# A change to a kernel

A Trainium2 kernel in raw Bass. Each change is traced through the code before it is run; then its result is given, and at the end why.

## The inputs

From the reference program:

~~~python
D_MODEL = 1024
BATCH = 1
SEQ = 512
DEPTH = 1
GRID_W = 64
CTX_LEN = 256
HEAD_DIM = 64
BRANCH_W = 256
N_BRANCH = 4
A_HQ = 4
A_HKV = 2
C_HQ = 4
C_HKV = 2
WINDOW = 128
Q_BLOCK = 128
F_GROUPS = 4
F_GROUP_W = 64
G_HEADS = 4
G_DK = 64
G_DV = 64
G_CHUNK = 32
N_EXPERTS = 16
N_GROUPS = 4
EXPERTS_PER_GROUP = N_EXPERTS // N_GROUPS
TOP_K = 2
D_EXPERT = 256
ROPE_THETA = 10000.0
EPS = 1e-6
MOD_CHUNKS = 6
IN_WIDTHS = (
    A_HQ * HEAD_DIM, A_HKV * HEAD_DIM, A_HKV * HEAD_DIM,
    F_GROUPS * F_GROUP_W,
    C_HQ * HEAD_DIM, C_HKV * HEAD_DIM, C_HKV * HEAD_DIM,
    G_HEADS * G_DK, G_HEADS * G_DK, G_HEADS * G_DK,
    G_HEADS * G_DV, G_HEADS * G_DV,
    N_BRANCH * D_MODEL,
)
IN_SPLITS = tuple(int(v) for v in np.cumsum(IN_WIDTHS)[:-1])
IN_COLS = int(sum(IN_WIDTHS))
kernel_name = 'hybrid_gated_branch_dit_trunk'
_drawn_inputs = setup_inputs
def setup_inputs(seed: int = 0) -> dict:
    key = jax.random.key(seed)
    ks = jax.random.split(key, 24)
    f32 = jnp.float32
    def nrm(k, shape, fan_in, gain=1.0):
        return jax.random.normal(k, shape, f32) * (gain * fan_in ** -0.5)
    def gain_vec(k, shape):
        return 1.0 + 0.05 * jax.random.normal(k, shape, f32)
    return {
        'x': jax.random.normal(ks[0], (BATCH, SEQ, D_MODEL), f32),
        'c': jax.random.normal(ks[1], (BATCH, D_MODEL), f32),
        'ctx': jax.random.normal(ks[2], (BATCH, CTX_LEN, D_MODEL), f32),
        'c_ctx': jax.random.normal(ks[3], (D_MODEL,), f32),
        'mod_w': nrm(ks[4], (DEPTH, D_MODEL, MOD_CHUNKS * D_MODEL), D_MODEL, 0.5),
        'mod_b': 0.01 * jax.random.normal(ks[5], (DEPTH, MOD_CHUNKS * D_MODEL), f32),
        'norm1_g': gain_vec(ks[6], (DEPTH, D_MODEL)),
        'norm2_g': gain_vec(ks[7], (DEPTH, D_MODEL)),
        'w_in': nrm(ks[8], (DEPTH, D_MODEL, IN_COLS), D_MODEL),
        'qnorm_a': gain_vec(ks[9], (DEPTH, HEAD_DIM)),
        'knorm_a': gain_vec(ks[10], (DEPTH, HEAD_DIM)),
        'qnorm_c': gain_vec(ks[11], (DEPTH, HEAD_DIM)),
        'knorm_c': gain_vec(ks[12], (DEPTH, HEAD_DIM)),
        'sink_c': 0.5 * jax.random.normal(ks[13], (DEPTH, C_HQ), f32),
        'hgrn_lb_logits': 0.5 * jax.random.normal(ks[14], (2, DEPTH, G_HEADS * G_DK), f32),
        'hgrn_onorm_g': gain_vec(ks[15], (DEPTH, G_DV)),
        'w_branch': nrm(ks[16], (DEPTH, N_BRANCH, BRANCH_W, D_MODEL), BRANCH_W),
        'w_out': nrm(ks[17], (DEPTH, D_MODEL, D_MODEL), D_MODEL),
        'router_w': nrm(ks[18], (D_MODEL, N_EXPERTS), D_MODEL),
        'router_b': 0.01 * jax.random.normal(ks[19], (N_EXPERTS,), f32),
        'moe_w1': nrm(ks[20], (DEPTH, N_EXPERTS, D_MODEL, D_EXPERT), D_MODEL),
        'moe_w3': nrm(ks[21], (DEPTH, N_EXPERTS, D_MODEL, D_EXPERT), D_MODEL),
        'moe_w2': nrm(ks[22], (DEPTH, N_EXPERTS, D_EXPERT, D_MODEL), D_EXPERT),
    }
def setup_inputs(seed=0):
    import zlib
    import numpy as np
    out = dict(_drawn_inputs(seed))
    spreads = {}
    factors = {'ctx': 3.568,
     'qnorm_a': 7.944,
     'knorm_a': 8.0,
     'qnorm_c': 7.936,
     'knorm_c': 7.038,
     'sink_c': 8.0,
     'hgrn_onorm_g': 4.815}
    for name, (base, spread) in spreads.items():
        noise = np.random.default_rng([zlib.crc32(name.encode()), seed]).standard_normal(out[name].shape)
        drawn = base * np.exp(spread * noise) if base else spread * noise
        out[name] = jnp.asarray(drawn.astype(out[name].dtype))
    for name, factor in factors.items():
        out[name] = (out[name] * factor).astype(out[name].dtype)
    return out
~~~

## The kernel

This version passes the check below. Parts that the changes do not touch are left out, as marked.

~~~python
from contextlib import ExitStack
import numpy as np
import concourse.bass as bass
from concourse import mybir
ALU = mybir.AluOpType
ACT = mybir.ActivationFunctionType
AX = mybir.AxisListType
F32 = mybir.dt.float32
P = 128
D = 1024
KD = D // P
SEQ, CTX = 512, 256
XT, CT = SEQ // P, CTX // P
NT = XT + CT
HD = 64
BW = 256
NB = 4
CH = 32
NCH = P // CH
NE, NG = 16, 4
FE = 256
EPS = 1e-6
SCALE = HD ** -0.5
NEG = -1e30
CW = 512
RING = 3
GRID_W = 64
TABLE = ["ident", "tri_fw", "tri_bw", "rem_fw", "rem_bw", "win_prev", "win_next"]
IND = len(TABLE) * P
LOW = IND + NCH
DFT = LOW + 16
TABW = DFT + 256
PROJ_ORDER = [3, 2, 4, 0, 1]
N_MOD01 = 4
N_PROJ = N_MOD01
N_GATE = N_PROJ + len(PROJ_ORDER)
N_MOD = N_GATE + 8
N_OUT = N_MOD + 8
N_LOADS = N_OUT + 2
def proj_groups():
    out = []
    for i, c in enumerate(PROJ_ORDER):
        n = N_PROJ + i
        if c == 1:
            out += [(n, c, "feat", ft) for ft in range(2)] + [(n, c, "tok", t) for t in range(XT)]
        else:
            out += [(n, c, "tok", t) for t in [4, 5, 0, 1, 2, 3]]
    return out
def attention_units():
    return [(0, h, t) for h in range(4) for t in range(XT)] + [(2, h, t) for h in range(4) for t in range(XT)]
def unit_keys(br, t):
    if br == 0:
        return list(range(NT)), 0
    return [4, 5] + list(range(max(0, t - 1), min(XT - 1, t + 1) + 1)), 256
def build(nc, A, out):
    ctx = ExitStack()
    with ctx:
        def sb(name, shape):
            return ctx.enter_context(nc.sbuf_tensor(name, shape, F32))
        def sem(name):
            return ctx.enter_context(nc.semaphore(name))
        tab = sb("tab", [P, TABW])
# ... lines 63 to 67 left out
        modc = sb("modc", [P, 48, 2])
        A1 = sb("A1", [P, KD, 2])
        A2 = sb("A2", [P, KD])
# ... lines 71 to 76 left out
        omlb = sb("omlb", [P, 512])
        rw = sb("rw", [P, KD, NE])
        stat = sb("stat", [P, 64])
        mhalf = sb("mhalf", [P, 12])
        edec = sb("edec", [P, NT, 4, NCH])
        gate = sb("gate", [P, XT, NE])
        arena = sb("arena", [P, 48400])
        def region(at, *shape):
            n = int(np.prod(shape))
            v = arena[:, at:at + n]
            if len(shape) == 1:
                return v
            names = "abcd"[:len(shape)]
            return v.rearrange(f"p ({' '.join(names)}) -> p {' '.join(names)}", **dict(zip(names, shape)))
        R_RING, R_HT, R_HC, R1 = 0, 12288, 16384, 18432
        R_YT, R_QK, R_V, R_G = 24576, 28672, 33280, 34816
# ... lines 93 to 108 left out
        H = region(R_G + 8704, 4, 18, HD)
# ... lines 110 to 124 left out
        PT = region(R_G + 8192, 2, 768)
# ... lines 126 to 130 left out
        m5bc = region(R1 + 5120, D)
        mcast = region(R_HC, KD, P)
        th = region(R_G, 2, SEQ)
        gtmp = region(R_G + 1024, 2, SEQ)
        xr = region(R_QK, XT, D)
        junk = region(R_G, D)
        xn2 = region(R_YT, XT, D)
        h2T = hT
        acc = region(R_YT, XT, D)
        WE = KD * FE
        wslot = [R_RING, R_RING + 3 * WE, R_G + 1088, R_G + 1088 + 3 * WE]
        w1 = [region(a, KD, FE) for a in wslot]
        w3 = [region(a + WE, KD, FE) for a in wslot]
        w2 = [region(a + 2 * WE, 2, D) for a in wslot]
        silu = region(R1, 2, SEQ)
        aT = region(R1 + 1024, 2, 2, SEQ)
        rt = region(R_HC, 2048)
        ps = ctx.enter_context(nc.psum_tensor("ps", [P, 8, 512], F32))
        def const(name):
            i = TABLE.index(name) * P
            return tab[:, i:i + P]
        ident = const("ident")
        rows_in, table_in, small_in = sem("rows_in"), sem("table_in"), sem("small_in")
        x_in = [sem(f"x_in{t}") for t in range(NT)]
        ring_in = [sem(f"ring_in{i}") for i in range(RING)]
        ring_used = sem("ring_used")
        dft_in, wb_in, xr_in, out_done = sem("dft_in"), sem("wb_in"), sem("xr_in"), sem("out_done")
        moe_in = [sem(f"moe_in{q}") for q in range(4)]
        moe_used = sem("moe_used")
        rowsT, cols_ready, econd_ready, cond_ready = sem("rowsT"), sem("cols_ready"), sem("econd_ready"), sem("cond_ready")
        a1_ready, ssq_done, xn_done = sem("a1_ready"), sem("ssq_done"), sem("xn_done")
        xT_done, cT_done, hT_x, hT_c = sem("xT_done"), sem("cT_done"), sem("hT_x"), sem("hT_c")
        pj_mm, pj_done, qk_zero = sem("pj_mm"), sem("pj_done"), sem("qk_zero")
        lb_zero, lb_exp, dve_step, act_step, pool_step = sem("lb_zero"), sem("lb_exp"), sem("dve_step"), sem("act_step"), sem("pool_step")
        f_ready, log_ready, cum_done, ex_ready, kq_ready = sem("f_ready"), sem("log_ready"), sem("cum_done"), sem("ex_ready"), sem("kq_ready")
# ... lines 166 to 173 left out
        yT_mm, yT_ready = sem("yT_mm"), sem("yT_ready")
        gate_mm, th_ready, gm_ready, merged_add = sem("gate_mm"), sem("th_ready"), sem("gm_ready"), sem("merged_add")
        mod_ready, mcast_ready, mbc_mm, mbc_ready = sem("mod_ready"), sem("mcast_ready"), sem("mbc_mm"), sem("mbc_ready")
        wo_mm, wo_add, ssq2, xn2_done, x2T_mm, h2T_ready = (
            sem("wo_mm"), sem("wo_add"), sem("ssq2"), sem("xn2_done"), sem("x2T_mm"), sem("h2T_ready"))
        rt_mm, rt_exp, gate_ready = sem("rt_mm"), sem("rt_exp"), sem("gate_ready")
        h_mm, silu_ready, a_done, y_mm, acc_done = sem("h_mm"), sem("silu_ready"), sem("a_done"), sem("y_mm"), sem("acc_done")
        res_ready, root_ask, root_done = sem("res_ready"), sem("root_ask"), sem("root_done")
        groups = proj_groups()
        units = attention_units()
        NU = len(units)
        order1 = [4, 5, 0, 1, 2, 3]
        fw_tiles, bw_tiles = [4, 5, 0, 1, 2, 3], [5, 4, 3, 2, 1, 0]
        def last_group(chunk):
            return max(g for g, x in enumerate(groups) if x[1] == chunk) + 1
        def ring_value(n):
            return 16 * (n // RING + 1)
        def state_slot(i):
            return i - 7 if i >= 8 else (17 if i % 2 else 0)
        block = ctx.enter_context(nc.Block())
        @block.sync
        def _(sp):
            mw = A["mod_w"][0].rearrange("(k p) c -> p k c", p=P)
            wi = A["w_in"][0].rearrange("(k p) c -> p k c", p=P)
            wo = A["w_out"][0].rearrange("(k p) c -> p k c", p=P)
            def load(n):
                if n >= RING:
                    sp.wait_ge(ring_used, n - RING + 1)
                if n < N_MOD01:
                    src = mw[:, :, n * CW:(n + 1) * CW]
                elif n < N_GATE:
                    c = PROJ_ORDER[n - N_PROJ]
                    src = wi[:, :, c * CW:(c + 1) * CW]
                elif n < N_MOD:
                    c = len(PROJ_ORDER) + n - N_GATE
                    src = wi[:, :, c * CW:(c + 1) * CW]
                elif n < N_OUT:
                    c = N_MOD01 + n - N_MOD
                    src = mw[:, :, c * CW:(c + 1) * CW]
                else:
                    c = n - N_OUT
                    src = wo[:, :, c * CW:(c + 1) * CW]
                sp.dma_start(ring[:, n % RING], src).then_inc(ring_in[n % RING], 16)
            def rowview(a):
                return a.rearrange("(k p) -> k p", p=P)
# ... lines 219 to 222 left out
            sp.dma_start(rows[72:80, :], rowview(A["norm2_g"][0])).then_inc(rows_in, 16)
            sp.dma_start(tab[:, :], A["table"]).then_inc(table_in, 16)
            load(0)
            xs = A["x"][0].rearrange("(t p) d -> t p d", p=P)
            cs = A["ctx"][0].rearrange("(t p) d -> t p d", p=P)
            for t in range(NT):
                sp.dma_start(xin[:, t], xs[t] if t < XT else cs[t - XT]).then_inc(x_in[t], 16)
                if t == 2:
                    load(1)
# ... lines 232 to 245 left out
            sp.wait_ge(qkT_ready, 7)
            sp.dma_start(xr, A["x"][0].rearrange("(t p) d -> p t d", p=P)).then_inc(xr_in, 16)
            sp.wait_ge(yT_ready, 6)
            sp.dma_start(wb, A["w_branch"][0].rearrange("b (k p) c -> p b k c", p=P)).then_inc(wb_in, 16)
            for n in range(N_GATE + 2, N_LOADS):
                load(n)
            def load_expert(q, e):
                sp.dma_start(w1[q], A["moe_w1"][0, e].rearrange("(k p) f -> p k f", p=P)).then_inc(moe_in[q], 16)
                sp.dma_start(w3[q], A["moe_w3"][0, e].rearrange("(k p) f -> p k f", p=P)).then_inc(moe_in[q], 16)
                sp.dma_start(w2[q], A["moe_w2"][0, e].rearrange("(k p) d -> p k d", p=P)).then_inc(moe_in[q], 16)
            sp.wait_ge(gm_ready, 32)
            sp.wait_ge(ssq2, XT)
            load_expert(2, 2)
            load_expert(3, 3)
            sp.wait_ge(ring_used, N_LOADS)
            load_expert(0, 0)
            load_expert(1, 1)
            for e in range(4, NE):
                sp.wait_ge(moe_used, e - 3)
                load_expert(e % 4, e)
            os = out[0].rearrange("(t p) d -> t p d", p=P)
            for t in range(XT):
                sp.wait_ge(res_ready, t + 1)
                sp.dma_start(os[t], acc[:, t]).then_inc(out_done, 16)
            sp.wait_ge(out_done, 16 * XT)
        @block.tensor
        def _(pe):
            def mm(o, l, r, start, stop):
                return nc.tensor.matmul(o, l, r, start=start, stop=stop, skip_group_check=True)
            def turn(o, i, n=P):
                return nc.tensor.transpose(o, i, ident[0:n, 0:n])
            pe.wait_ge(table_in, 16)
            pe.wait_ge(rows_in, 80)
            turn(ps[:, 0, 0:80], rows[0:80, :], 80).then_inc(rowsT, 1)
            def mod_load(n, bank, ct0):
                pe.wait_ge(ring_in[n % RING], ring_value(n))
                for j in range(4):
                    ct = ct0 + j
                    for k in range(KD):
                        last = mm(ps[:, bank, 2 * ct:2 * ct + 2], ring[:, n % RING, k, j * P:(j + 1) * P],
                                  cond[:, k, :], k == 0, k == KD - 1)
                last.then_inc(ring_used, 1)
# ... lines 288 to 422 left out
            def scores(u):
# ... lines 424 to 428 left out
                S = ps[:, 2 * (u % 2):2 * (u % 2) + 2, :].rearrange("p b n -> p (b n)")
# ... lines 430 to 442 left out
            def turn_probs(u):
                br, h, t = units[u]
                tiles, _ = unit_keys(br, t)
                pe.wait_ge(p_ready, u + 1)
                if u >= 1:
                    pe.wait_ge(pt_act, u)
                    pe.wait_ge(pt_dve, u)
                for i in range(len(tiles)):
                    last = turn(ps[:, 4 + i // 4, (i % 4) * P:(i % 4 + 1) * P], Pr[:, u % 2, i * P:(i + 1) * P])
                last.then_inc(pt_mm, 1)
            def probs_v(u):
                br, h, t = units[u]
                tiles, _ = unit_keys(br, t)
                pe.wait_ge(pt_act, u + 1)
                pe.wait_ge(pt_dve, u + 1)
                if u >= 2:
                    pe.wait_ge(y_norm, u - 1)
                at = (P if br else 0) + (h // 2) * HD
                for i, kt in enumerate(tiles):
                    last = mm(ps[:, 6 + u % 2, 0:HD], PT[:, u % 2, i * P:(i + 1) * P], v[:, kt, at:at + HD],
                              i == 0, i == len(tiles) - 1)
                last.then_inc(pv_done, 1)
# ... lines 465 to 512 left out
            for half in range(2):
                n = N_OUT + half
                pe.wait_ge(ring_in[n % RING], ring_value(n))
                for t in range(XT):
# ... lines 517 to 521 left out
                    last.then_inc(wo_mm, 1)
                pe.wait_ge(wo_mm, XT * (half + 1))
                nc.tensor.sem_inc(ring_used, 1)
            pe.wait_ge(xn2_done, XT)
            for k in range(KD):
                if k >= 2:
                    pe.wait_ge(h2T_ready, k - 1)
                for t in range(XT):
                    last = turn(ps[:, 2 + k % 2, t * P:(t + 1) * P], xn2[:, t, k * P:(k + 1) * P])
                last.then_inc(x2T_mm, 1)
            pe.wait_ge(h2T_ready, KD)
            for t in range(XT):
                for k in range(KD):
                    last = mm(ps[:, 4, t * NE:(t + 1) * NE], h2T[:, k, t * P:(t + 1) * P], rw[:, k, :], k == 0, k == KD - 1)
            last.then_inc(rt_mm, 1)
            pe.wait_ge(rt_exp, 1)
            with pe.Fori(0, NE // 4) as i:
                for q in range(4):
                    pe.wait_ge(moe_in[q], 48 * i + 48)
                    for f in range(2):
                        pe.wait_ge(a_done, 8 * i + (2 * q + f + 1))
                        for w, bank in ((w1[q], f), (w3[q], 2 + f)):
                            for k in range(KD):
                                last = mm(ps[:, bank, :], w[:, k, f * P:(f + 1) * P], h2T[:, k, :], k == 0, k == KD - 1)
                        last.then_inc(h_mm, 1)
                    pe.wait_ge(a_done, 8 * i + (2 * q + 4))
                    for m in range(8):
                        t, half = m // 2, m % 2
                        pe.wait_ge(acc_done, 32 * i + (8 * q + m + 1))
                        for f in range(2):
                            last = mm(ps[:, 4 + m % 4, :], aT[:, q % 2, f, t * P:(t + 1) * P],
                                      w2[q][:, f, half * 512:(half + 1) * 512], f == 0, f == 1)
                        last.then_inc(y_mm, 1)
                    pe.wait_ge(y_mm, 32 * i + 8 * q + 8)
                    nc.tensor.sem_inc(moe_used, 1)
        @block.scalar
        def _(act):
            A_ = nc.scalar.activation
            for t in range(NT):
                act.wait_ge(x_in[t], 16)
                A_(gf[:, 0:2, :].rearrange("p a b -> p (a b)"), xin[:, t], ACT.Square,
                   accum_out=stat[:, t:t + 1]).then_inc(ssq_done, 1)
                act.wait_ge(ssq_done, t + 1)
            act.wait_ge(cols_ready, 1)
            A_(econd[:, :], cols[:, 0:16], ACT.Exp, scale=-1.0).then_inc(econd_ready, 1)
            act.wait_ge(a1_ready, 1)
            for k in range(KD):
                act.wait_ge(xT_done, k + 1)
                A_(hT[:, k, :], ps[:, 2 + k % 2, :], ACT.Identity, bias=modc[:, k, 0:1], scale=A1[:, k, 0:1]).then_inc(hT_x, 1)
            act.wait_ge(lb_zero, 1)
            A_(omlb[:, :], omlb[:, :], ACT.Exp).then_inc(lb_exp, 1)
            def copy(o, i):
                return A_(o, i, ACT.Copy)
# ... lines 575 to 577 left out
            for g, (n, c, kind, t) in enumerate(groups):
                act.wait_ge(pj_mm, g + 1)
                B = ps[:, 6 + g % 2, :]
                heads = lambda a, b: B[:, a:b].rearrange("p (h e) -> p h e", e=HD)
                def queries(first, B=B, t=t):
                    return copy(qk[:, t, first:first + 4, :].rearrange("p (a b) e -> p b a e", a=2),
                                B[:, 0:256].rearrange("p (b a e) -> p b a e", b=2, a=2))
# ... lines 585 to 636 left out
            for j in range(7):
                act.wait_ge(qkT_mm, j + 1)
                B = ps[:, 2 + j % 2, :]
# ... lines 640 to 646 left out
            def pt_copy(u):
                act.wait_ge(pt_mm, u + 1)
                if u >= 2:
                    act.wait_ge(pv_done, u - 1)
                copy(PT[:, u % 2, 0:512], ps[:, 4, :]).then_inc(pt_act, 1)
            for u, (br, h, t) in enumerate(units):
                tiles, lo = unit_keys(br, t)
                w = len(tiles) * P
                S = ps[:, 2 * (u % 2):2 * (u % 2) + 2, :].rearrange("p b n -> p (b n)")
# ... lines 656 to 672 left out
            for g in range(32):
                act.wait_ge(gate_mm, g + 1)
                if g >= 2:
                    act.wait_ge(gm_ready, g - 1)
                A_(th[:, g % 2, :], ps[:, g % 2, :], ACT.Tanh, scale=0.5).then_inc(th_ready, 1)
            for i in range(2):
                act.wait_ge(mbc_mm, i + 1)
                copy((m2bc, m5bc)[i], ps[:, 4:6, :].rearrange("p a b -> p (a b)")).then_inc(mbc_ready, 1)
            for t in range(XT):
                act.wait_ge(wo_add, XT + t + 1)
                if t:
                    act.wait_ge(ssq2, t)
                A_(junk, xr[:, t], ACT.Square, accum_out=stat[:, 32 + t:33 + t]).then_inc(ssq2, 1)
            for k in range(KD):
                act.wait_ge(x2T_mm, k + 1)
                A_(h2T[:, k, :], ps[:, 2 + k % 2, :], ACT.Identity, bias=modc[:, 3 * KD + k, 0:1], scale=A2[:, k:k + 1]).then_inc(h2T_ready, 1)
            act.wait_ge(rt_mm, 1)
            A_(rt[:, 0:64], ps[:, 4, 0:64], ACT.Exp, scale=-1.0).then_inc(rt_exp, 1)
            with act.Fori(0, NE // 4) as i:
                for q in range(4):
                    for f in range(2):
                        act.wait_ge(h_mm, 8 * i + (2 * q + f + 1))
                        act.wait_ge(a_done, 8 * i + (2 * q + f + 1))
                        A_(silu[:, f, :], ps[:, f, :], ACT.Silu).then_inc(silu_ready, 1)
        @block.vector
        def _(dve):
            V = nc.vector
            steps = [0]
            def link(ins):
                steps[0] += 1
                ins.then_inc(dve_step, 1)
                dve.wait_ge(dve_step, steps[0])
            roots = [0]
            def rsqrt(o, i, inv):
                V.tensor_scalar(o, i, inv, EPS, ALU.mult, ALU.add).then_inc(root_ask, 1)
                roots[0] += 1
                dve.wait_ge(root_done, roots[0])
# ... lines 710 to 719 left out
            for t in range(NT):
                dve.wait_ge(x_in[t], 16)
                V.tensor_scalar(xin[:, t], xin[:, t], stat[:, t:t + 1], None, ALU.mult).then_inc(xn_done, 1)
            dve.wait_ge(ring_used, N_MOD01)
            link(V.tensor_tensor(modc[:, 0:16, :], ps[:, 1, 0:32].rearrange("p (c s) -> p c s", s=2),
                                 cols[:, 16:32].unsqueeze(2).broadcast_to([P, 16, 2]), ALU.add))
            V.scalar_tensor_tensor(A1[:, :, :], modc[:, 8:16, :], 1.0, cols[:, 64:72].unsqueeze(2).broadcast_to([P, KD, 2]),
                                   ALU.add, ALU.mult).then_inc(a1_ready, 1)
            dve.wait_ge(a1_ready, 1)
            for k in range(KD):
                dve.wait_ge(cT_done, k + 1)
                V.tensor_scalar(hcT[:, k, :], ps[:, 4 + k % 2, 0:256], A1[:, k, 1:2], modc[:, k, 1:2], ALU.mult, ALU.add).then_inc(hT_c, 1)
            dve.wait_ge(small_in, 160)
            V.tensor_tensor(omlb[:, :], lb[:, :], lb[:, :], ALU.subtract).then_inc(lb_zero, 1)
# ... lines 734 to 740 left out
            def silu_of(x, e, groups_done):
                dve.wait_ge(pj_done, groups_done)
                link(V.tensor_scalar(e, e, 1.0, None, ALU.add))
                link(V.reciprocal(e, e))
                link(V.tensor_tensor(x, x, e, ALU.mult))
# ... lines 746 to 806 left out
            for t in range(NT):
                X = qk[:, t]
# ... lines 809 to 814 left out
            def pt_copy(u):
                br, h, t = units[u]
                w = len(unit_keys(br, t)[0]) * P
                dve.wait_ge(pt_mm, u + 1)
                if u >= 2:
                    dve.wait_ge(pv_done, u - 1)
                if w > 512:
                    V.tensor_copy(PT[:, u % 2, 512:w], ps[:, 5, 0:w - 512]).then_inc(pt_dve, 1)
                else:
                    V.sem_inc(pt_dve, 1)
            def normalise(u):
                br, h, t = units[u]
                b3 = 8 + 4 * (u % 4)
                dve.wait_ge(p_ready, u + 1)
                if br:
                    link(V.tensor_tensor(stat[:, b3 + 1:b3 + 2], stat[:, b3 + 1:b3 + 2], stat[:, b3 + 2:b3 + 3], ALU.add))
                link(V.reciprocal(stat[:, b3 + 3:b3 + 4], stat[:, b3 + 1:b3 + 2]))
                dve.wait_ge(pv_done, u + 1)
                V.tensor_scalar((yC if br else yA)[:, t, h * HD:(h + 1) * HD], ps[:, 6 + u % 2, 0:HD],
                                stat[:, b3 + 3:b3 + 4], None, ALU.mult).then_inc(y_norm, 1)
            for u, (br, h, t) in enumerate(units):
                tiles, lo = unit_keys(br, t)
                w = len(tiles) * P
                S = ps[:, 2 * (u % 2):2 * (u % 2) + 2, :].rearrange("p b n -> p (b n)")
# ... lines 839 to 870 left out
            for m in range(2 * XT):
# ... lines 872 to 876 left out
                link(V.tensor_tensor(gtmp[:, m % 2, :], ps[:, m % 2, :], m2bc[:, cut], ALU.mult))
                V.tensor_tensor(xr[:, t, cut], xr[:, t, cut], gtmp[:, m % 2, :], ALU.add).then_inc(wo_add, 1)
            dve.wait_ge(ssq2, XT)
            rsqrt(stat[:, 32:36], stat[:, 32:36], 1.0 / D)
            for t in range(XT):
                V.tensor_scalar(xn2[:, t], xr[:, t], stat[:, 32 + t:33 + t], None, ALU.mult).then_inc(xn2_done, 1)
            def rank(o, x, n, work):
                g, eqm = (rt[:, work + a * 256:work + a * 256 + n * 16].rearrange("p (n e j) -> p n e j", e=4, j=4) for a in range(2))
                xj = x.unsqueeze(2).broadcast_to([P, n, 4, 4])
                xe = x.unsqueeze(3).broadcast_to([P, n, 4, 4])
                low = tab[:, LOW:LOW + 16].rearrange("p (e j) -> p e j", e=4).unsqueeze(1).broadcast_to([P, n, 4, 4])
                V.tensor_tensor(g, xj, xe, ALU.is_gt)
                link(V.tensor_tensor(eqm, xj, xe, ALU.is_equal))
                link(V.tensor_tensor(eqm, eqm, low, ALU.mult))
                link(V.tensor_tensor(g, g, eqm, ALU.add))
                link(V.tensor_reduce(o, g, AX.X, ALU.add))
            dve.wait_ge(rt_exp, 1)
            sc, bi, sel = rt[:, 0:64], rt[:, 64:128], rt[:, 128:192]
            g16 = lambda a: a.rearrange("p (n e) -> p n e", e=4)
# ... lines 896 to 906 left out
            link(V.tensor_tensor(g16(sel), g16(sel), gr.unsqueeze(2).broadcast_to([P, 16, 4]), ALU.mult))
            link(V.tensor_tensor(sc, sc, sel, ALU.mult))
            link(V.tensor_reduce(rt[:, 224:228], sc.rearrange("p (t e) -> p t e", t=XT), AX.X, ALU.add))
            link(V.reciprocal(rt[:, 228:232], rt[:, 224:228]))
            link(V.tensor_tensor(gate[:, :, :], sc.rearrange("p (t e) -> p t e", t=XT),
                                 rt[:, 228:232].unsqueeze(2).broadcast_to([P, XT, NE]), ALU.mult))
            dve.wait_ge(x2T_mm, KD)
            link(V.memset(acc, 0.0))
            V.sem_inc(a_done, 2)
            V.sem_inc(acc_done, 4)
            with dve.Fori(0, NE // 4) as i:
                for q in range(4):
                    for f in range(2):
                        dve.wait_ge(silu_ready, 8 * i + (2 * q + f + 1))
                        V.tensor_tensor(aT[:, q % 2, f, :], silu[:, f, :], ps[:, 2 + f, :], ALU.mult).then_inc(a_done, 1)
                    for m in range(8):
                        t, half = m // 2, m % 2
                        dve.wait_ge(y_mm, 32 * i + (8 * q + m + 1))
                        a = acc[:, t, half * 512:(half + 1) * 512]
                        V.scalar_tensor_tensor(a, ps[:, 4 + m % 4, :], gate[:, t, bass.ds(4 * i + q, 1)], a, ALU.mult, ALU.add).then_inc(acc_done, 1)
            dve.wait_ge(acc_done, 4 + 8 * NE)
            for t in range(XT):
                link(V.tensor_tensor(acc[:, t], acc[:, t], m5bc, ALU.mult))
                V.tensor_tensor(acc[:, t], acc[:, t], xr[:, t], ALU.add).then_inc(res_ready, 1)
        @block.gpsimd
        def _(pool):
            G = nc.gpsimd
            steps = [0]
            def link(ins):
                steps[0] += 1
                ins.then_inc(pool_step, 1)
                pool.wait_ge(pool_step, steps[0])
            roots = [0]
            def root(o):
                roots[0] += 1
                pool.wait_ge(root_ask, roots[0])
                G.tensor_tensor(o, o, mhalf[:, 0:o.shape[1]], ALU.pow).then_inc(root_done, 1)
            link(G.memset(mhalf[:, :], -0.5))
            link(G.memset(qk[:, XT:NT, 0:4, :], 0.0))
            G.memset(qk[:, XT:NT, 6:10, :], 0.0).then_inc(qk_zero, 1)
            root(stat[:, 0:NT])
            pool.wait_ge(table_in, 16)
            pool.wait_ge(kq_ready, NT)
            pool.wait_ge(qkinT_done, XT)
            pool.wait_ge(pj_done, last_group(4))
            for s in range(2 * NT):
                t = (fw_tiles, bw_tiles)[s % 2][s // 2]
                if s >= 2:
                    pool.wait_ge(kv_done, s - 1)
                G.tensor_tensor(Vexp[:, s % 2], gv[:, t].rearrange("p (h e) -> p h e", h=4).unsqueeze(2).broadcast_to([P, 4, NCH, HD]),
                                tab[:, IND:IND + NCH].unsqueeze(1).unsqueeze(3).broadcast_to([P, 4, NCH, HD]),
                                ALU.mult).then_inc(vexp_ready, 1)
            for t in range(XT):
                root(stat[:, 24:28])
            pool.wait_ge(small_in, 160)
            for t in range(NT):
                root(stat[:, 40:52])
                if t >= XT:
                    continue
                pool.wait_ge(qk_norm, t + 1)
                x1, x2 = qk[:, t, :, 0:32], qk[:, t, :, 32:64]
                co = rope[:, t, 0:1, :].broadcast_to([P, 12, 32])
                si = rope[:, t, 1:2, :].broadcast_to([P, 12, 32])
                G.tensor_tensor(rtmp[:, 0], x1, co, ALU.mult)
                G.tensor_tensor(rtmp[:, 1], x2, si, ALU.mult)
                G.tensor_tensor(rtmp[:, 2], x1, si, ALU.mult)
                link(G.tensor_tensor(rtmp[:, 3], x2, co, ALU.mult))
                G.tensor_tensor(x1, rtmp[:, 0], rtmp[:, 1], ALU.subtract)
                last = G.tensor_tensor(x2, rtmp[:, 2], rtmp[:, 3], ALU.add)
                last.then_inc(rope_done, 1)
                pool.wait_ge(rope_done, t + 1)
            for g in range(8, 32):
                pool.wait_ge(gm_ready, g + 1)
                G.tensor_tensor(merged[:, g % 8, :], merged[:, g % 8, :], gtmp[:, g % 2, :], ALU.add).then_inc(merged_add, 1)
            root(stat[:, 32:36])
_INS = ['x', 'c', 'ctx', 'c_ctx', 'mod_w', 'mod_b', 'norm1_g', 'norm2_g', 'w_in', 'qnorm_a', 'knorm_a', 'qnorm_c',
        'knorm_c', 'sink_c', 'hgrn_lb_logits', 'hgrn_onorm_g', 'w_branch', 'w_out', 'router_w', 'router_b',
        'moe_w1', 'moe_w3', 'moe_w2']
def shape_tables():
    s, t = np.meshgrid(np.arange(P), np.arange(P), indexing="ij")
    same = s // CH == t // CH
    parts = {
        "ident": s == t,
        "tri_fw": same & (s <= t), "tri_bw": same & (s >= t),
        "rem_fw": same & (s > t), "rem_bw": same & (s < t),
        "win_prev": np.where(t >= s, 0.0, NEG), "win_next": np.where(t <= s, 0.0, NEG),
    }
    table = np.zeros((P, TABW), np.float64)
    for i, name in enumerate(TABLE):
        table[:, i * P:(i + 1) * P] = parts[name]
    table[:, IND:IND + NCH] = np.arange(P)[:, None] // CH == np.arange(NCH)[None]
    e, j = np.meshgrid(np.arange(4), np.arange(4), indexing="ij")
    table[:, LOW:LOW + 16] = (j < e).reshape(1, 16)
    a = 2 * np.pi * (np.outer(np.arange(HD), np.arange(HD)) % HD) / HD
    for g in range(2):
        r = slice(g * HD, (g + 1) * HD)
        table[r, DFT + g * HD:DFT + (g + 1) * HD] = np.cos(a)
        table[r, DFT + P + g * HD:DFT + P + (g + 1) * HD] = -np.sin(a)
    b = 2 * np.pi * (np.outer(np.arange(SEQ), np.arange(SEQ)) % SEQ) / SEQ
    norm = (SEQ * HD) ** -0.5
# ... lines 1007 to 1013 left out
def kernel(**inputs):
# ... lines 1015 to 1022 left out
    for key, a in arrays.items():
        args[key[3:]] = nc.dram_tensor(key, a.shape, mybir.dt.from_np(a.dtype), kind="ExternalInput").ap()
    out = nc.dram_tensor("out_0", (1, SEQ, D), F32, kind="ExternalOutput").ap()
# ... lines 1026 to 1029 left out
~~~

## The check

Each version is built for the chip and then run in the instruction-level simulator with its race detector on. The run must end, and the outputs must be finite and agree with the reference within bounds. A version can fail by a data race, a semaphore race, a deadlock, NaN or inf, wrong values, a read of memory that it has not written, or a refusal by the build. The simulator fills memory that was never written with NaN and refuses most reads of bytes that still belong to an earlier tile.

## Change 1, to the kernel above

~~~diff
--- before.py
+++ after.py
@@ -25,11 +25,14 @@
 CW = 512
 RING = 3
 GRID_W = 64
-TABLE = ["ident", "tri_fw", "tri_bw", "rem_fw", "rem_bw", "win_prev", "win_next"]
+TABLE = ["ident", "tri_fw", "tri_bw", "rem_fw", "rem_bw", "win_prev", "win_next", "before", "ones", "iota"]
 IND = len(TABLE) * P
 LOW = IND + NCH
 DFT = LOW + 16
-TABW = DFT + 256
+TOK = DFT + 256
+EOFF = TOK + 4
+TABW = EOFF + NE
+CAP = P
 PROJ_ORDER = [3, 2, 4, 0, 1]
 N_MOD01 = 4
 N_PROJ = N_MOD01
@@ -80,6 +83,11 @@
         mhalf = sb("mhalf", [P, 12])
         edec = sb("edec", [P, NT, 4, NCH])
         gate = sb("gate", [P, XT, NE])
+        slot_of = ctx.enter_context(nc.sbuf_tensor("slot_of", [P, XT, 2], mybir.dt.int32))
+        tok_of = ctx.enter_context(nc.sbuf_tensor("tok_of", [P, NE], mybir.dt.int32))
+        extra = ctx.enter_context(nc.sbuf_tensor("extra", [P, 1], mybir.dt.int32))
+        xd = nc.dram_tensor("xd", (SEQ, D), F32, kind="Internal").ap()
+        ye = nc.dram_tensor("ye", (NE * P, D), F32, kind="Internal").ap()
         arena = sb("arena", [P, 48400])
         def region(at, *shape):
             n = int(np.prod(shape))
@@ -136,14 +144,18 @@
         junk = region(R_G, D)
         xn2 = region(R_YT, XT, D)
         h2T = hT
-        acc = region(R_YT, XT, D)
+        hg = region(R_HT, 2, D)
+        hgT = region(R_HT + 2048, KD, P)
+        pick = region(R_HT + 3072, 2, XT, P)
+        ys = region(R_YT, 2, D)
+        sl = region(R_YT + 2048, 2 * P)
+        aT = region(R_YT + 2304, 2, P)
         WE = KD * FE
         wslot = [R_RING, R_RING + 3 * WE, R_G + 1088, R_G + 1088 + 3 * WE]
         w1 = [region(a, KD, FE) for a in wslot]
         w3 = [region(a + WE, KD, FE) for a in wslot]
         w2 = [region(a + 2 * WE, 2, D) for a in wslot]
-        silu = region(R1, 2, SEQ)
-        aT = region(R1 + 1024, 2, 2, SEQ)
+        yg = region(R1, 2, 2, D)
         rt = region(R_HC, 2048)
         ps = ctx.enter_context(nc.psum_tensor("ps", [P, 8, 512], F32))
         def const(name):
@@ -156,7 +168,6 @@
         ring_used = sem("ring_used")
         dft_in, wb_in, xr_in, out_done = sem("dft_in"), sem("wb_in"), sem("xr_in"), sem("out_done")
         moe_in = [sem(f"moe_in{q}") for q in range(4)]
-        moe_used = sem("moe_used")
         rowsT, cols_ready, econd_ready, cond_ready = sem("rowsT"), sem("cols_ready"), sem("econd_ready"), sem("cond_ready")
         a1_ready, ssq_done, xn_done = sem("a1_ready"), sem("ssq_done"), sem("xn_done")
         xT_done, cT_done, hT_x, hT_c = sem("xT_done"), sem("cT_done"), sem("hT_x"), sem("hT_c")
@@ -177,7 +188,15 @@
         wo_mm, wo_add, ssq2, xn2_done, x2T_mm, h2T_ready = (
             sem("wo_mm"), sem("wo_add"), sem("ssq2"), sem("xn2_done"), sem("x2T_mm"), sem("h2T_ready"))
         rt_mm, rt_exp, gate_ready = sem("rt_mm"), sem("rt_exp"), sem("gate_ready")
-        h_mm, silu_ready, a_done, y_mm, acc_done = sem("h_mm"), sem("silu_ready"), sem("a_done"), sem("y_mm"), sem("acc_done")
+        xs_done, pos_mm, route_ready, slot_step = sem("xs_done"), sem("pos_mm"), sem("route_ready"), sem("slot_step")
+        pick_ready, pick_mm, tok_ready = sem("pick_ready"), sem("pick_mm"), sem("tok_ready")
+        hg_in = [sem(f"hg_in{i}") for i in range(2)]
+        ys_out = [sem(f"ys_out{i}") for i in range(2)]
+        yg_in = [sem(f"yg_in{i}") for i in range(2)]
+        hg_mm, hgT_act, hgT_dve = sem("hg_mm"), sem("hgT_act"), sem("hgT_dve")
+        h_mm, silu_ready, a_done, y_mm, ys_done = sem("h_mm"), sem("silu_ready"), sem("a_done"), sem("y_mm"), sem("ys_done")
+        shift_done = sem("shift_done")
+        add_done, gather_go = sem("add_done"), sem("gather_go")
         res_ready, root_ask, root_done = sem("res_ready"), sem("root_ask"), sem("root_done")
         groups = proj_groups()
         units = attention_units()
@@ -188,6 +207,12 @@
             return max(g for g, x in enumerate(groups) if x[1] == chunk) + 1
         def ring_value(n):
             return 16 * (n // RING + 1)
+        def extra_rounds(eng, body):
+            eng.wait_ge(route_ready, 1)
+            n = eng.value_load(extra[0:1, 0:1], min_val=0, max_val=3)
+            with eng.If(n > 0):
+                with eng.Fori(1, n + 1) as r:
+                    body(r)
         def state_slot(i):
             return i - 7 if i >= 8 else (17 if i % 2 else 0)
         block = ctx.enter_context(nc.Block())
@@ -250,23 +275,31 @@
             for n in range(N_GATE + 2, N_LOADS):
                 load(n)
             def load_expert(q, e):
-                sp.dma_start(w1[q], A["moe_w1"][0, e].rearrange("(k p) f -> p k f", p=P)).then_inc(moe_in[q], 16)
-                sp.dma_start(w3[q], A["moe_w3"][0, e].rearrange("(k p) f -> p k f", p=P)).then_inc(moe_in[q], 16)
-                sp.dma_start(w2[q], A["moe_w2"][0, e].rearrange("(k p) d -> p k d", p=P)).then_inc(moe_in[q], 16)
+                e = bass.ds(e, 1)
+                sp.dma_start(w1[q], A["moe_w1"][0, e].rearrange("e (k p) f -> p (e k) f", p=P)).then_inc(moe_in[q], 16)
+                sp.dma_start(w3[q], A["moe_w3"][0, e].rearrange("e (k p) f -> p (e k) f", p=P)).then_inc(moe_in[q], 16)
+                sp.dma_start(w2[q], A["moe_w2"][0, e].rearrange("e (k p) d -> p (e k) d", p=P)).then_inc(moe_in[q], 16)
             sp.wait_ge(gm_ready, 32)
             sp.wait_ge(ssq2, XT)
             load_expert(2, 2)
             load_expert(3, 3)
+            sp.wait_ge(xn2_done, XT)
+            sp.dma_start(xd.rearrange("(t p) d -> p t d", p=P), xn2).then_inc(xs_done, 16)
             sp.wait_ge(ring_used, N_LOADS)
             load_expert(0, 0)
             load_expert(1, 1)
-            for e in range(4, NE):
-                sp.wait_ge(moe_used, e - 3)
-                load_expert(e % 4, e)
+            def weights(r, first=0):
+                with sp.Fori(first, NE // 4) as i:
+                    for q in range(4):
+                        sp.wait_ge(y_mm, NE * r + 4 * i + (q - 3))
+                        load_expert(q, 4 * i + q)
+            weights(0, first=1)
+            extra_rounds(sp, weights)
             os = out[0].rearrange("(t p) d -> t p d", p=P)
             for t in range(XT):
-                sp.wait_ge(res_ready, t + 1)
-                sp.dma_start(os[t], acc[:, t]).then_inc(out_done, 16)
+                if t == 0:
+                    sp.wait_ge(res_ready, 1)
+                sp.dma_start(os[t], xr[:, t]).then_inc(out_done, 16)
             sp.wait_ge(out_done, 16 * XT)
         @block.tensor
         def _(pe):
@@ -534,26 +567,44 @@
                 for k in range(KD):
                     last = mm(ps[:, 4, t * NE:(t + 1) * NE], h2T[:, k, t * P:(t + 1) * P], rw[:, k, :], k == 0, k == KD - 1)
             last.then_inc(rt_mm, 1)
-            pe.wait_ge(rt_exp, 1)
-            with pe.Fori(0, NE // 4) as i:
-                for q in range(4):
-                    pe.wait_ge(moe_in[q], 48 * i + 48)
-                    for f in range(2):
-                        pe.wait_ge(a_done, 8 * i + (2 * q + f + 1))
-                        for w, bank in ((w1[q], f), (w3[q], 2 + f)):
-                            for k in range(KD):
-                                last = mm(ps[:, bank, :], w[:, k, f * P:(f + 1) * P], h2T[:, k, :], k == 0, k == KD - 1)
+            pe.wait_ge(gate_ready, 1)
+            sel = rt[:, 128:192].rearrange("p (t e) -> p t e", t=XT)
+            for t in range(XT + 1):
+                for s_ in range(min(t, XT - 1) + 1):
+                    last = mm(ps[:, 5, t * NE:(t + 1) * NE], const("before") if s_ == t else const("ones"), sel[:, s_, :],
+                              s_ == 0, s_ == min(t, XT - 1))
+            last.then_inc(pos_mm, 1)
+            def experts(r):
+                for e in range(NE):
+                    pe.wait_ge(pick_ready, NE * r + (e + 1))
+                    for t in range(XT):
+                        last = mm(ps[:, 3, e:e + 1], pick[:, e % 2, t, :], tab[:, TOK + t:TOK + t + 1], t == 0, t == XT - 1)
+                    last.then_inc(pick_mm, 1)
+                with pe.Fori(0, NE // 4) as i:
+                    for q in range(4):
+                        j = NE * r + 4 * i + q
+                        pe.wait_ge(hg_in[q % 2], 16 * (NE // 2 * r + 2 * i + (q // 2 + 1)))
+                        for k in range(KD):
+                            last = turn(ps[:, k // 4, (k % 4) * P:(k % 4 + 1) * P], hg[:, q % 2, k * P:(k + 1) * P])
+                        last.then_inc(hg_mm, 1)
+                        pe.wait_ge(moe_in[q], 48 * (NE // 4 * r + i + 1))
+                        pe.wait_ge(hgT_act, j + 1)
+                        pe.wait_ge(hgT_dve, j + 1)
+                        for w, at in ((w1[q], 0), (w3[q], 256)):
+                            for f in range(2):
+                                for k in range(KD):
+                                    last = mm(ps[:, 2, at + f * P:at + (f + 1) * P], w[:, k, f * P:(f + 1) * P], hgT[:, k, :],
+                                              k == 0, k == KD - 1)
                         last.then_inc(h_mm, 1)
-                    pe.wait_ge(a_done, 8 * i + (2 * q + 4))
-                    for m in range(8):
-                        t, half = m // 2, m % 2
-                        pe.wait_ge(acc_done, 32 * i + (8 * q + m + 1))
-                        for f in range(2):
-                            last = mm(ps[:, 4 + m % 4, :], aT[:, q % 2, f, t * P:(t + 1) * P],
-                                      w2[q][:, f, half * 512:(half + 1) * 512], f == 0, f == 1)
+                        pe.wait_ge(a_done, j + 1)
+                        pe.wait_ge(ys_done, j + 1)
+                        for half in range(2):
+                            for f in range(2):
+                                last = mm(ps[:, 4 + 2 * (q % 2) + half, :], aT[:, f, :], w2[q][:, f, half * 512:(half + 1) * 512],
+                                          f == 0, f == 1)
                         last.then_inc(y_mm, 1)
-                    pe.wait_ge(y_mm, 32 * i + 8 * q + 8)
-                    nc.tensor.sem_inc(moe_used, 1)
+            experts(0)
+            extra_rounds(pe, experts)
         @block.scalar
         def _(act):
             A_ = nc.scalar.activation
@@ -688,12 +739,24 @@
                 A_(h2T[:, k, :], ps[:, 2 + k % 2, :], ACT.Identity, bias=modc[:, 3 * KD + k, 0:1], scale=A2[:, k:k + 1]).then_inc(h2T_ready, 1)
             act.wait_ge(rt_mm, 1)
             A_(rt[:, 0:64], ps[:, 4, 0:64], ACT.Exp, scale=-1.0).then_inc(rt_exp, 1)
-            with act.Fori(0, NE // 4) as i:
-                for q in range(4):
-                    for f in range(2):
-                        act.wait_ge(h_mm, 8 * i + (2 * q + f + 1))
-                        act.wait_ge(a_done, 8 * i + (2 * q + f + 1))
-                        A_(silu[:, f, :], ps[:, f, :], ACT.Silu).then_inc(silu_ready, 1)
+            def experts(r):
+                if not isinstance(r, int):
+                    act.wait_ge(add_done, 2 * XT * r)
+                with act.Fori(0, NE // 4) as i:
+                    for q in range(4):
+                        j = NE * r + 4 * i + q
+                        act.wait_ge(hg_mm, j + 1)
+                        for k in range(KD // 2):
+                            last = A_(hgT[:, k, :], ps[:, 0, k * P:(k + 1) * P], ACT.Identity,
+                                      bias=modc[:, 3 * KD + k, 0:1], scale=A2[:, k:k + 1])
+                        last.then_inc(hgT_act, 1)
+                        act.wait_ge(h_mm, j + 1)
+                        A_(sl, ps[:, 2, 0:256], ACT.Silu).then_inc(silu_ready, 1)
+                        act.wait_ge(ys_done, j + 3)
+                        row = bass.ds(P * (4 * i + q), P)
+                        act.dma_start(ye[row, :], ys[:, q % 2]).then_inc(ys_out[q % 2], 16)
+            experts(0)
+            extra_rounds(act, experts)
         @block.vector
         def _(dve):
             V = nc.vector
@@ -910,24 +973,82 @@
             link(V.reciprocal(rt[:, 228:232], rt[:, 224:228]))
             link(V.tensor_tensor(gate[:, :, :], sc.rearrange("p (t e) -> p t e", t=XT),
                                  rt[:, 228:232].unsqueeze(2).broadcast_to([P, XT, NE]), ALU.mult))
-            dve.wait_ge(x2T_mm, KD)
-            link(V.memset(acc, 0.0))
-            V.sem_inc(a_done, 2)
-            V.sem_inc(acc_done, 4)
-            with dve.Fori(0, NE // 4) as i:
-                for q in range(4):
-                    for f in range(2):
-                        dve.wait_ge(silu_ready, 8 * i + (2 * q + f + 1))
-                        V.tensor_tensor(aT[:, q % 2, f, :], silu[:, f, :], ps[:, 2 + f, :], ALU.mult).then_inc(a_done, 1)
-                    for m in range(8):
-                        t, half = m // 2, m % 2
-                        dve.wait_ge(y_mm, 32 * i + (8 * q + m + 1))
-                        a = acc[:, t, half * 512:(half + 1) * 512]
-                        V.scalar_tensor_tensor(a, ps[:, 4 + m % 4, :], gate[:, t, bass.ds(4 * i + q, 1)], a, ALU.mult, ALU.add).then_inc(acc_done, 1)
-            dve.wait_ge(acc_done, 4 + 8 * NE)
-            for t in range(XT):
-                link(V.tensor_tensor(acc[:, t], acc[:, t], m5bc, ALU.mult))
-                V.tensor_tensor(acc[:, t], acc[:, t], xr[:, t], ALU.add).then_inc(res_ready, 1)
+            dve.wait_ge(dve_step, steps[0])
+            V.sem_inc(gate_ready, 1)
+            tE = lambda a: a.rearrange("p (t e) -> p t e", t=XT)
+            over_e = lambda a: a.unsqueeze(2).broadcast_to([P, XT, NE])
+            posm, sv, eqm, eqs = rt[:, 256:320], rt[:, 320:384], rt[:, 400:464], rt[:, 480:544]
+            hi, nmax = rt[:, 384:388], rt[:, 464:468]
+            place, base, wt, cut_, win = (rt[:, 560 + 8 * a:568 + 8 * a].rearrange("p (t c) -> p t c", c=2) for a in range(5))
+            dve.wait_ge(pos_mm, 1)
+            eoff = tab[:, EOFF:EOFF + NE].unsqueeze(1).broadcast_to([P, XT, NE])
+            link(V.tensor_scalar(tE(sv), eoff, 1.0, None, ALU.add))
+            link(V.tensor_tensor(sv, sv, sel, ALU.mult))
+            link(V.tensor_reduce(hi, tE(sv), AX.X, ALU.max))
+            link(V.tensor_tensor(tE(eqm), tE(sv), over_e(hi), ALU.is_equal))
+            for to, val in ((place, tE(ps[:, 5, 0:64])), (base, eoff), (wt, gate[:, :, :])):
+                link(V.tensor_tensor(tE(eqs), tE(eqm), val, ALU.mult))
+                link(V.tensor_reduce(to[:, :, 1], tE(eqs), AX.X, ALU.add))
+                link(V.tensor_tensor(tE(eqs), tE(sel), val, ALU.mult))
+                link(V.tensor_reduce(to[:, :, 0], tE(eqs), AX.X, ALU.add))
+                link(V.tensor_tensor(to[:, :, 0], to[:, :, 0], to[:, :, 1], ALU.subtract))
+            link(V.scalar_tensor_tensor(posm, ps[:, 5, 0:64], 1.0, sel, ALU.add, ALU.mult))
+            link(V.tensor_scalar(posm, posm, -1.0, None, ALU.add))
+            link(V.tensor_reduce(nmax[:, 0:1], ps[:, 5, 64:80], AX.X, ALU.max))
+            for m in range(1, 4):
+                link(V.tensor_scalar(nmax[:, m:m + 1], nmax[:, 0:1], CAP * m + 0.5, None, ALU.is_gt))
+            link(V.tensor_reduce(nmax[:, 0:1], nmax[:, 1:4], AX.X, ALU.add))
+            V.tensor_copy(extra[:, :], nmax[:, 0:1]).then_inc(route_ready, 1)
+            dve.wait_ge(xs_done, 16)
+            V.sem_inc(ys_done, 2)
+            V.sem_inc(ys_out[0], 16)
+            V.sem_inc(ys_out[1], 16)
+            def experts(r):
+                if not isinstance(r, int):
+                    for par in range(2):
+                        dve.wait_ge(hg_in[par], 16 * (NE // 2 * r))
+                    dve.wait_ge(add_done, 2 * XT * r)
+                    V.tensor_scalar(posm, posm, -float(CAP), None, ALU.add).then_inc(shift_done, 1)
+                    V.tensor_scalar(place, place, -float(CAP), None, ALU.add).then_inc(shift_done, 1)
+                    dve.wait_ge(shift_done, 2 * r)
+                for e in range(NE):
+                    if e >= 2 or not isinstance(r, int):
+                        dve.wait_ge(pick_mm, NE * r + (e - 1))
+                    V.tensor_tensor(pick[:, e % 2], const("iota").unsqueeze(1).broadcast_to([P, XT, P]),
+                                    tE(posm)[:, :, e:e + 1].broadcast_to([P, XT, P]), ALU.is_equal).then_inc(pick_ready, 1)
+                    if e % 4 == 3:
+                        dve.wait_ge(pick_mm, NE * r + (e + 1))
+                        V.tensor_copy(tok_of[:, e - 3:e + 1], ps[:, 3, e - 3:e + 1]).then_inc(tok_ready, 1)
+                V.tensor_scalar(cut_, place, 0.0, P - 1.0, ALU.max, ALU.min).then_inc(slot_step, 1)
+                dve.wait_ge(slot_step, 4 * r + 1)
+                V.tensor_tensor(win, cut_, place, ALU.is_equal).then_inc(slot_step, 1)
+                dve.wait_ge(slot_step, 4 * r + 2)
+                V.tensor_tensor(win, win, wt, ALU.mult).then_inc(slot_step, 1)
+                V.tensor_tensor(slot_of[:, :, :], cut_, base, ALU.add).then_inc(slot_step, 1)
+                with dve.Fori(0, NE // 4) as i:
+                    for q in range(4):
+                        j = NE * r + 4 * i + q
+                        dve.wait_ge(hg_mm, j + 1)
+                        for k in range(KD // 2, KD):
+                            last = V.tensor_scalar(hgT[:, k, :], ps[:, 1, (k - 4) * P:(k - 3) * P], A2[:, k:k + 1],
+                                                   modc[:, 3 * KD + k, 0:1], ALU.mult, ALU.add)
+                        last.then_inc(hgT_dve, 1)
+                        dve.wait_ge(silu_ready, j + 1)
+                        V.tensor_tensor(aT.rearrange("p f n -> p (f n)"), sl, ps[:, 2, 256:512], ALU.mult).then_inc(a_done, 1)
+                        dve.wait_ge(y_mm, j + 1)
+                        dve.wait_ge(ys_out[q % 2], 16 * (NE // 2 * r + 2 * i + (q // 2 + 1)))
+                        bank = 4 + 2 * (q % 2)
+                        V.tensor_tensor(ys[:, q % 2], ps[:, bank:bank + 2, :].rearrange("p b n -> p (b n)"), m5bc,
+                                        ALU.mult).then_inc(ys_done, 1)
+                dve.wait_ge(slot_step, 4 * r + 4)
+                for t in range(XT):
+                    dve.wait_ge(yg_in[t % 2], 64 * r + 32 * (t // 2 + 1))
+                    for c in range(2):
+                        V.scalar_tensor_tensor(xr[:, t], yg[:, t % 2, c], win[:, t, c:c + 1], xr[:, t], ALU.mult, ALU.add).then_inc(add_done, 1)
+                        dve.wait_ge(add_done, 2 * XT * r + 2 * t + c + 1)
+            experts(0)
+            extra_rounds(dve, experts)
+            V.sem_inc(res_ready, 1)
         @block.gpsimd
         def _(pool):
             G = nc.gpsimd
@@ -979,6 +1100,26 @@
                 pool.wait_ge(gm_ready, g + 1)
                 G.tensor_tensor(merged[:, g % 8, :], merged[:, g % 8, :], gtmp[:, g % 2, :], ALU.add).then_inc(merged_add, 1)
             root(stat[:, 32:36])
+            pool.wait_ge(xs_done, 16)
+            def experts(r):
+                for e in range(NE):
+                    pool.wait_ge(tok_ready, 4 * r + (e // 4 + 1))
+                    if e >= 2 or not isinstance(r, int):
+                        pool.wait_ge(hg_mm, NE * r + (e - 1))
+                    G.sem_inc(gather_go, 1)
+                    G.indirect_dma_start(hg[:, e % 2], None, xd, bass.IndirectOffsetOnAxis(ap=tok_of[:, e:e + 1], axis=0))\
+                        .then_inc(hg_in[e % 2], 16)
+                for par in range(2):
+                    pool.wait_ge(ys_out[par], 16 * (NE // 2) * r + 16 * (NE // 2 + 1))
+                for t in range(XT):
+                    if t >= 2 or not isinstance(r, int):
+                        pool.wait_ge(add_done, 2 * XT * r + 2 * (t - 1) if t >= 2 else 2 * XT * r)
+                    G.sem_inc(gather_go, 1)
+                    for c in range(2):
+                        G.indirect_dma_start(yg[:, t % 2, c], None, ye, bass.IndirectOffsetOnAxis(ap=slot_of[:, t, c:c + 1], axis=0))\
+                            .then_inc(yg_in[t % 2], 16)
+            experts(0)
+            extra_rounds(pool, experts)
 _INS = ['x', 'c', 'ctx', 'c_ctx', 'mod_w', 'mod_b', 'norm1_g', 'norm2_g', 'w_in', 'qnorm_a', 'knorm_a', 'qnorm_c',
         'knorm_c', 'sink_c', 'hgrn_lb_logits', 'hgrn_onorm_g', 'w_branch', 'w_out', 'router_w', 'router_b',
         'moe_w1', 'moe_w3', 'moe_w2']
@@ -989,6 +1130,7 @@
         "ident": s == t,
         "tri_fw": same & (s <= t), "tri_bw": same & (s >= t),
         "rem_fw": same & (s > t), "rem_bw": same & (s < t),
+        "before": s < t, "ones": np.ones((P, P)), "iota": t,
         "win_prev": np.where(t >= s, 0.0, NEG), "win_next": np.where(t <= s, 0.0, NEG),
     }
     table = np.zeros((P, TABW), np.float64)
@@ -997,6 +1139,8 @@
     table[:, IND:IND + NCH] = np.arange(P)[:, None] // CH == np.arange(NCH)[None]
     e, j = np.meshgrid(np.arange(4), np.arange(4), indexing="ij")
     table[:, LOW:LOW + 16] = (j < e).reshape(1, 16)
+    table[:, TOK:TOK + XT] = np.arange(P)[:, None] + P * np.arange(XT)[None]
+    table[:, EOFF:EOFF + NE] = P * np.arange(NE)
     a = 2 * np.pi * (np.outer(np.arange(HD), np.arange(HD)) % HD) / HD
     for g in range(2):
         r = slice(g * HD, (g + 1) * HD)
~~~

### Trace

1. The diff by hunk.
   - Constants: three TABLE matrices, TOK, EOFF, CAP.
   - Buffers: int32 `slot_of`, `tok_of`, `extra`; DRAM `xd`, `ye`.
   - Regions: `hg`, `hgT`, `pick` over h2T; `ys`, `sl`, `aT` over xn2; `yg` at R1. `acc` and `silu` go.
   - Semaphores: `moe_used` and `acc_done` go, about twenty arrive; `extra_rounds` is added.
   - sync: `xd` store, looped weight loads, output from `xr`.
   - tensor: position counts (bank 5), token ids (bank 3), per-expert transposes (banks 0 and 1), hidden layer (bank 2), output (banks 4 to 7).
   - scalar: half of `hgT`, silu, store to `ye`.
   - vector: routing arithmetic, picks, the other half of `hgT`, `ys`, final adds.
   - gpsimd: gathers from `xd` and `ye`.
   - host table: new columns.

2. Space. TABW goes from 1172 to 1576 floats, 1616 bytes more, and the int32 tensors add 32+64+4. Growth is about 1.7 KB. The other tensors are partly left out, so the total cannot be formed.

3. Overlays. R_HT is 12288: `hg` 12288–14336, `hgT` to 15360, `pick` to 16384, exactly h2T. The last h2T reads are the router matmuls. `pick` is written after `dve.wait_ge(pos_mm, 1)`, and `hg` after `tok_ready`, which is later still. The matrix engine completes matmuls in program order (the Trainium skill, TensorE page), so both follow those reads.
   `ys`, `sl`, `aT` lie at 24576–27136, on xn2. The vector queue passes `wait_ge(xs_done, 16)` before any `hgT_dve`; `sl` needs `h_mm`, which needs `hgT_dve`. The store from xn2 has therefore ended.
   `yg` covers 18432–22528, and `m5bc` starts at 23552. The line placing `m2bc` is left out, but its last read precedes all expert work.

4. Table and counts. `before[s,t] = s < t` as stationary gives out[t,e] = the number of earlier tokens in the tile. `ones` adds earlier tiles, and t=4 uses only `ones`, giving totals in columns 64–80. Groups in bank 5 run one after another, so clearing bits spoils no finished sum. `sel` is final before `gate_ready`, behind a linked wait. DFT columns still fall at DFT, since IND follows len(TABLE).

5. Routing arithmetic. `posm` is (pos+1)*sel-1, so -1 when unselected. `rt` spans are 256–320, 320–384, 384–388, 400–464, 464–468, 480–544, 560–600: disjoint. `hi` finds the higher expert; column 0 is the sum minus column 1. A vector op never has two PSUM inputs here. `extra` counts m with nmax > 128m+0.5, so 512 tokens gives 3 extra rounds. Every dependent step is linked.

6. Picks. e=0,1: no wait. e=2 waits `pick_mm` 1, so slot 0 has been read. At e=3 vector waits `pick_mm` 4, then copies bank 3 columns 0–4. Could tensor write column 4 in bank 3 during that copy? It needs `pick_ready` 5, from the pick queued after the copy on a strict FIFO engine. That closes the bank conflict. e=15 waits 14, then 16. Empty slots yield token 0, a legal row.

7. Gathers into `hg`. e=0 waits `tok_ready` 1; e=2 waits `hg_mm` 1; e=15 waits `tok_ready` 4 and `hg_mm` 14. Tensor waits 16*(2i+q//2+1): e=0 gives 16, e=2 gives 32, e=15 gives 128. Each parity has one gather in flight when its value is awaited, so no partial counts mix.

8. Expert loop, j=0. Transposes fill banks 0 and 1; scalar reads bank 0, vector bank 1. Hidden matmuls write bank 2 after both halves. Silu reads bank 2, then vector reads it after `silu_ready`: no overlap. Output waits `a_done` 1 and `ys_done` 1, met by the initial 2. `ys` waits `y_mm` 1 and `ys_out[0]` 16, the initial increment. Scalar waits `ys_done` 3 and stores.
   j=2: output into banks 4, 5 waits `ys_done` 3, so `ys` 0 was evacuated. `ys` 2 waits `ys_out[0]` 32, so store 0 landed.
   j=15: `ys_done` 16 and `ys_out[1]` 128 are reachable.
   Single `sl` and `aT`: `h_mm` j+1 implies `a_done` j, and vector passed `y_mm` j before writing `aT` again. `hgT` is rewritten after `hg_mm` j+1, behind the earlier hidden matmuls. No cycle appears.

9. Does adding 16 to `ys_out` from vector make a semaphore race? The DMA page asks for a dedicated semaphore that is zero at first DMA use; this one is 16. Yet the first store needs `ys_done` 3, whose `ys` write follows the seed, and successive stores of one parity are separated by waits. Every awaited total is unambiguous and a multiple of 16. Whether a builder check objects is not shown; the arithmetic is sound.

10. Weights. Expert 4i+q waits `y_mm` 4i+q-3: e=4 waits 1, e=15 waits 12, each the last reader of the slot. `moe_in` is awaited only in full 48s. Merging `(e k)` is contiguous, as e's stride is 8 times k's, and 2 times for w2.

11. Return gather. gpsimd waits both `ys_out` at 144 = 16 seed + 8 stores. All 2048 `ye` rows have been written; indices are 128e plus a clipped 0–127. `slot_of` was written earlier on vector's FIFO, ahead of the `ys` that this wait covers. `yg` for t=2 waits `add_done` 2, t=3 waits 4. Vector waits 32, then 64, for each pair. `win` zeroes slots outside the round; `m5bc` is already in `ys`, so `xr` receives the right sum.

12. Extra rounds, r=1. Vector waits 128 on each `hg_in` and `add_done` 8, shifts by 128, waits `shift_done` 2. Scalar waits `add_done` 8 before overwriting `ye`; gpsimd e=0 waits `hg_mm` 15; weights e=0 wait `y_mm` 13. `yg` waits reach 96 and 128. All consistent.

13. End. `res_ready` is raised after waits on the last `add_done`, so the stores read finished `xr`. `moe_used` and `acc_done` have no remaining printed user.

14. Weighing. The riskiest access is the gather from `ye` by `slot_of`; `pool.wait_ge(ys_out[par], 16 * (NE // 2) * r + 16 * (NE // 2 + 1))` closes it. Residual risk is the seeded DMA semaphore, unseen space and builder treatment of register loops. The forecast is a pass.

Verdict before the run: it passes the check (chance of passing: 77 in 100).

### Result

The version passed the check.

## Why change 1 passed

A near version failed with a semaphore race:

~~~text
SemaphoreRace: Pool (I-6176) waits for semaphore $116 out_done >= 16, which can be met by SP (I-282) (incremented it to 16) and also by SP (I-284) (incremented it to 32): on hardware the wait may pass after either.
~~~

From that version to this one (the hunks that bear on the fault; 10 others are left out):

~~~diff
--- before.py
+++ after.py
@@ -196,5 +196,6 @@
         hg_mm, hgT_act, hgT_dve = sem("hg_mm"), sem("hgT_act"), sem("hgT_dve")
         h_mm, silu_ready, a_done, y_mm, ys_done = sem("h_mm"), sem("silu_ready"), sem("a_done"), sem("y_mm"), sem("ys_done")
-        lo_done = sem("lo_done")
+        shift_done = sem("shift_done")
+        add_done, gather_go = sem("add_done"), sem("gather_go")
         res_ready, root_ask, root_done = sem("res_ready"), sem("root_ask"), sem("root_done")
         groups = proj_groups()
@@ -297,6 +298,7 @@
             os = out[0].rearrange("(t p) d -> t p d", p=P)
             for t in range(XT):
-                sp.wait_ge(res_ready, t + 1)
-                sp.dma_start(os[t], yg[:, t % 2, 0]).then_inc(out_done, 16)
+                if t == 0:
+                    sp.wait_ge(res_ready, 1)
+                sp.dma_start(os[t], xr[:, t]).then_inc(out_done, 16)
             sp.wait_ge(out_done, 16 * XT)
         @block.tensor
@@ -1029,11 +1041,13 @@
                         V.tensor_tensor(ys[:, q % 2], ps[:, bank:bank + 2, :].rearrange("p b n -> p (b n)"), m5bc,
                                         ALU.mult).then_inc(ys_done, 1)
+                dve.wait_ge(slot_step, 4 * r + 4)
+                for t in range(XT):
+                    dve.wait_ge(yg_in[t % 2], 64 * r + 32 * (t // 2 + 1))
+                    for c in range(2):
+                        V.scalar_tensor_tensor(xr[:, t], yg[:, t % 2, c], win[:, t, c:c + 1], xr[:, t], ALU.mult, ALU.add).then_inc(add_done, 1)
+                        dve.wait_ge(add_done, 2 * XT * r + 2 * t + c + 1)
             experts(0)
             extra_rounds(dve, experts)
-            for t in range(XT):
-                dve.wait_ge(yg_in[t % 2], 32 * (t // 2 + 1))
-                V.scalar_tensor_tensor(xr[:, t], yg[:, t % 2, 0], glo[:, t:t + 1], xr[:, t], ALU.mult, ALU.add).then_inc(lo_done, 1)
-                dve.wait_ge(lo_done, t + 1)
-                V.scalar_tensor_tensor(yg[:, t % 2, 0], yg[:, t % 2, 1], ghi[:, t:t + 1], xr[:, t], ALU.mult, ALU.add).then_inc(res_ready, 1)
+            V.sem_inc(res_ready, 1)
         @block.gpsimd
         def _(pool):
@@ -1093,18 +1107,18 @@
                     if e >= 2 or not isinstance(r, int):
                         pool.wait_ge(hg_mm, NE * r + (e - 1))
-                    pool.wait_ge(xs_done, 16)
+                    G.sem_inc(gather_go, 1)
                     G.indirect_dma_start(hg[:, e % 2], None, xd, bass.IndirectOffsetOnAxis(ap=tok_of[:, e:e + 1], axis=0))\
                         .then_inc(hg_in[e % 2], 16)
+                for par in range(2):
+                    pool.wait_ge(ys_out[par], 16 * (NE // 2) * r + 16 * (NE // 2 + 1))
+                for t in range(XT):
+                    if t >= 2 or not isinstance(r, int):
+                        pool.wait_ge(add_done, 2 * XT * r + 2 * (t - 1) if t >= 2 else 2 * XT * r)
+                    G.sem_inc(gather_go, 1)
+                    for c in range(2):
+                        G.indirect_dma_start(yg[:, t % 2, c], None, ye, bass.IndirectOffsetOnAxis(ap=slot_of[:, t, c:c + 1], axis=0))\
+                            .then_inc(yg_in[t % 2], 16)
             experts(0)
             extra_rounds(pool, experts)
-            pool.wait_ge(route_ready, 1)
-            n = pool.value_load(extra[0:1, 0:1], min_val=0, max_val=3)
-            for par in range(2):
-                pool.wait_ge(ys_out[par], 16 * (NE // 2) * n + 16 * (NE // 2 + 1))
-            for t in range(XT):
-                pool.wait_ge(out_done, 16 * max(t - 1, 0))
-                for c in range(2):
-                    G.indirect_dma_start(yg[:, t % 2, c], None, ye, bass.IndirectOffsetOnAxis(ap=slot_of[:, t, c:c + 1], axis=0))\
-                        .then_inc(yg_in[t % 2], 16)
 _INS = ['x', 'c', 'ctx', 'c_ctx', 'mod_w', 'mod_b', 'norm1_g', 'norm2_g', 'w_in', 'qnorm_a', 'knorm_a', 'qnorm_c',
         'knorm_c', 'sink_c', 'hgrn_lb_logits', 'hgrn_onorm_g', 'w_branch', 'w_out', 'router_w', 'router_b',
~~~

The place most easily broken is reuse of the two-slot `yg` buffer: tile 2's gather refills the slot of tile 0.

In the near version `sp.dma_start(os[t], yg[:, t % 2, 0])` stored from `yg`, and the gather waited on `pool.wait_ge(out_done, 16 * max(t - 1, 0))`, which is 16 at t=2. Stores 0 and 1 were gated only by `res_ready` 1 and 2, so both could be in flight on `out_done`. The message names two SP increments, to 16 and to 32, that can meet the Pool wait; these are likely those two stores.

The deciding rule is in the message and on the DMA page: a semaphore shared by two DMAs in flight can reach 16 through parts of both. On a chip the refill could then overwrite bytes store 0 still reads (not run).

This version stores from `xr` and frees `yg` by `add_done`. Only the vector engine raises it, and `dve.wait_ge(add_done, 2 * XT * r + 2 * t + c + 1)` follows each add. At t=2 the gather waits for 2, after both adds of tile 0. `out_done` is awaited only at 64, the total of all four stores.

The trace in hindsight. Step 11 decided it: `add_done` 2 and 4 recount correctly and guard `yg`; step 13 follows the stores from `xr`. Step 14 instead ranked the `ye` gather as riskiest; its 144 also recounts, as a 16 seed plus eight stores.



Step 2 could not total the space, and step 3 could not see where `m2bc` lies, but its argument from order of use does not need the placing. The result settles the space doubt and step 9's question of whether a check objects to the seeded `ys_out`. It does not settle the DMA page's rule that such a semaphore be 0 at first DMA use on a chip.

To carry over. When a double-buffered DMA target is freed by a DMA completion count, check whether two DMAs on that one semaphore can be in flight at the awaited value; a count raised by the consuming engine, with a wait after each step, leaves no such doubt.
